# A change to a kernel

A Trainium2 kernel in Tile for eight cores. Each change is traced through the code before it is run; then its result is given, and at the end why.

## The inputs

From the reference program:

~~~python
D_MODEL = 2048
BATCH = 1
SEQ = 256
DEPTH = 1
GRID_W = 64
CTX_LEN = 256
EPS = 1e-6
N_BRANCH = 3
N_MOD = 6
N_HEADS = 16
N_KV_HEADS = 4
HEAD_DIM = 128
GROUP = N_HEADS // N_KV_HEADS
ROPE_PAIRS = HEAD_DIM // 4
ROPE_THETA = 10000.0
Q_BLOCK = 128
Q_WIDTH = N_HEADS * HEAD_DIM
KV_WIDTH = N_KV_HEADS * HEAD_DIM
LRU_WIDTH = D_MODEL
LRU_BLOCKS = 16
LRU_BLOCK = LRU_WIDTH // LRU_BLOCKS
LRU_CONV = 4
LRU_C = 8.0
SC_WIDTH = D_MODEL
SC_CONV = 3
PEER_HEADS = 8
PEER_NKEYS = 128
PEER_EXPERTS = PEER_NKEYS * PEER_NKEYS
PEER_QDIM = 256
PEER_TOPK = 16
PEER_BLOCK = 64
IN_SPLITS = (Q_WIDTH, KV_WIDTH, KV_WIDTH, LRU_WIDTH, LRU_WIDTH, SC_WIDTH, SC_WIDTH, SC_WIDTH, N_BRANCH * D_MODEL)
IN_WIDTH = Q_WIDTH + 2 * KV_WIDTH + 2 * LRU_WIDTH + 3 * SC_WIDTH + N_BRANCH * D_MODEL
kernel_name = 'hybrid_dit_gqa_rglru_shortconv_peer'
~~~

The reference program's inputs, by name, type and shape, before any split over the cores:

~~~text
x: bfloat16 [1, 256, 2048]
c: bfloat16 [1, 2048]
ctx: bfloat16 [1, 256, 2048]
c_ctx: bfloat16 [2048]
w_mod: bfloat16 [1, 2048, 12288]
b_mod: bfloat16 [1, 12288]
norm_mix: bfloat16 [1, 2048]
norm_ffn: bfloat16 [1, 2048]
w_in: bfloat16 [1, 2048, 19456]
q_norm: bfloat16 [1, 128]
k_norm: bfloat16 [1, 128]
lru_conv_w: bfloat16 [1, 4, 2048]
lru_conv_b: bfloat16 [1, 2048]
lru_wa: bfloat16 [1, 2, 16, 128, 128]
lru_ba: bfloat16 [1, 2, 2048]
lru_wx: bfloat16 [1, 2, 16, 128, 128]
lru_bx: bfloat16 [1, 2, 2048]
lru_lambda: bfloat16 [1, 2, 2048]
sc_conv_w: bfloat16 [1, 3, 2048]
sc_conv_b: bfloat16 [1, 2048]
w_o_attn: bfloat16 [1, 2048, 2048]
w_o_lru: bfloat16 [1, 2048, 2048]
w_o_sc: bfloat16 [1, 2048, 2048]
w_out: bfloat16 [1, 2048, 2048]
peer_wq: bfloat16 [1, 2048, 2048]
peer_k1: bfloat16 [1, 8, 128, 128]
peer_k2: bfloat16 [1, 8, 128, 128]
peer_u: bfloat16 [1, 16384, 2048]
peer_v: bfloat16 [1, 16384, 2048]
~~~

## The kernel

This version passes the check below. Parts that the changes do not touch are left out, as marked.

~~~python
import numpy as np
import concourse.bass as bass
from concourse import mybir
from concourse.kernels.custom_comms.mesh import (
    tile_mesh_allgather_device,
    tile_mesh_alltoall_device,
)
DT = mybir.dt
F32, F16, BF, U32 = DT.float32, DT.float16, DT.bfloat16, DT.uint32
ACT = mybir.ActivationFunctionType
ALU = mybir.AluOpType
AX = mybir.AxisListType
ALL = ("core_a", "core_b", "hbm")
GROUPS = [list(range(8))]
D = 2048
EPS = 1e-6
NEG = -3.0e38
def input_shard_spec():
    return {
# ... lines 20 to 28 left out
        "w_o_attn": (None, None, ALL),
        "w_o_lru": (None, None, ALL),
        "w_o_sc": (None, None, ALL),
# ... lines 32 to 39 left out
def rope_tables():
    inv = 10000.0 ** (-np.arange(32, dtype=np.float32) / 32)
    t = np.arange(256)
    ang = np.stack([(t // 64)[:, None] * inv, (t % 64)[:, None] * inv], 1).astype(np.float32)
    c, s = np.cos(ang), np.sin(ang)
    cc = np.stack([c, c], 2)
    ss = np.stack([-s, s], 2)
    tab = np.stack([cc, ss], 1).reshape(2, 128, 2, 128)
    return np.ascontiguousarray(tab.transpose(1, 2, 0, 3)).astype(np.float32)
def kernel(tc, ins, outs):
    nc = tc.nc
    ET = mybir.EngineType
    with (
# ... lines 53 to 65 stand in the diff
    ET = mybir.EngineType
    out = outs[0]
    pid = nc.sync.partition_id()
    V, S, P, T = nc.vector, nc.scalar, nc.gpsimd, nc.tensor
    c_rope = nc.inline_tensor(rope_tables(), name="c_rope")
    c_ident = nc.inline_tensor(np.eye(128, dtype=np.float32), name="c_ident")
    c_iota = nc.inline_tensor(np.tile(np.arange(128, dtype=np.float32), (128, 1)), name="c_iota")
    def ps(shape, dtype=F32, name="mm"):
        return pm.tile(shape, dtype, name=name, tag="mm")
    def pst(shape, dtype, name="tp"):
        return pt.tile(shape, dtype, name=name, tag="tp")
    def b8(shape, dtype=BF, name="b8"):
# ... lines 78 to 93 stand in the diff
                in_=view[256 * q : 256 * q + 256, :].rearrange("(k p) n -> p k n", p=128),
            )
        return t
    v128 = lambda ap: ap.rearrange("(k p) -> k p", p=128)
    ident = cst.tile([128, 128], F32, name="ident")
    S.dma_start(out=ident[:], in_=c_ident[:, :])
    rows1 = cst.tile([32, 128], BF, name="rows1")
    nc.sync.dma_start(out=rows1[0:16, :], in_=v128(ins["c"][0]))
    S.dma_start(out=rows1[16:32, :], in_=v128(ins["c_ctx"][:]))
    rows2 = cst.tile([28, 128], BF, name="rows2")
    nc.sync.dma_start(
        out=rows2[0:12, :],
        in_=ins["b_mod"][0].rearrange("(j r k p) -> r j k p", j=6, r=8, k=2)[bass.ds(pid, 1)].rearrange(
# ... lines 107 to 109 left out
    S.dma_start(out=rows2[12:28, :], in_=v128(ins["norm_mix"][0]))
    rows3 = cst.tile([7, 256], BF, name="rows3")
    P.dma_start(out=rows3[0:1, :], in_=ins["norm_ffn"][0:1, :])
    nc.sync.dma_start(
        out=rows3[1:7, :],
        in_=ins["b_mod"][0].rearrange("(j r c) -> r j c", j=6, r=8)[bass.ds(pid, 1)].rearrange("o j c -> (o j) c"),
    )
    rows = cst.tile([32, 128], BF, name="rows")
    smalls = {}
    r0 = 0
    def addrows(key, ap, n):
        nonlocal r0
        P.dma_start(out=rows[r0 : r0 + n, :], in_=ap)
        smalls[key] = r0
        r0 += n
    addrows("lam", ins["lru_lambda"][0].rearrange("w (k p) -> (w k) p", p=128), 4)
    addrows("ba", ins["lru_ba"][0].rearrange("w (k p) -> (w k) p", p=128), 4)
    addrows("bx", ins["lru_bx"][0].rearrange("w (k p) -> (w k) p", p=128), 4)
    addrows("cw", ins["lru_conv_w"][0].rearrange("w (k p) -> (w k) p", p=128), 8)
    addrows("cb", v128(ins["lru_conv_b"][0]), 2)
    addrows("sw", ins["sc_conv_w"][0].rearrange("w (k p) -> (w k) p", p=128), 6)
    addrows("sb", v128(ins["sc_conv_b"][0]), 2)
# ... lines 132 to 139 stand in the diff
        src = (ins["x"] if i < 2 else ins["ctx"])[0, (i % 2) * 128 : (i % 2) * 128 + 128, :]
        for q in range(2):
            nc.sync.dma_start(out=xr[:, q * 1024 : q * 1024 + 1024], in_=src[:, q * 1024 : q * 1024 + 1024])
        xrs.append(xr)
    win = ins["w_in"]
    def wcols(base, name):
        return wchunk(win[0, :, bass.ds(pid * 256 + base, 256)], name)
    kvoff = nc.sync.snap((pid // 2) * 128)
    load_x(0)
    load_x(1)
    load_mod(0)
    load_mod(1)
# ... lines 152 to 154 left out
    idb = cst.tile([128, 128], BF, name="idb")
# ... lines 156 to 162 left out
    colp = pst([128, 32], BF, "colp")
    T.transpose(colp[:], rows1[:], idb[0:32, 0:32])
# ... lines 165 to 168 left out
    V.scalar_tensor_tensor(sil[:], sil[:], 1.0, cc_[:], ALU.add, ALU.mult)
    s16 = cst.tile([128, 16, 2], F16, name="s16")
    V.tensor_scalar(s16[:], sil[:].rearrange("p (l k) -> p k l", l=2), 0.5, None, ALU.mult)
    colp2 = pst([128, 28], BF, "colp2")
    T.transpose(colp2[:], rows2[:], idb[0:28, 0:28])
# ... lines 174 to 185 left out
    def scale_x(i):
        V.tensor_scalar(rst[:, i : i + 1], ssq[:, i : i + 1], 1.0 / D, EPS, ALU.mult, ALU.add)
        P.tensor_tensor(rst[:, i : i + 1], rst[:, i : i + 1], mhalf[:, 0:1], ALU.pow)
        V.tensor_scalar(xns[i][:], xrs[i][:], rst[:, i : i + 1], None, ALU.mult)
    def transpose_x(i):
        for h in range(2):
            tp = pst([128, 8, 128], F16)
            for k in range(8):
                kt = h * 8 + k
                T.transpose(tp[:, k, :], xns[i][:, kt * 128 : kt * 128 + 128], id16[:])
# ... lines 196 to 198 left out
            else:
                S.activation(dst, tp[:], ACT.Copy)
    def modulate(l):
        for k in range(16):
# ... lines 203 to 206 left out
            elif k % 8 == 5 or (k % 4 == 1 and l == 1):
                P.tensor_scalar(h, h, a, b, ALU.mult, ALU.add)
            else:
                V.tensor_scalar(h, h, a, b, ALU.mult, ALU.add)
# ... lines 211 to 216 left out
    mp = ps([128, 2, 2, 2], F32, "mp01")
    def mod_first(j):
        for k in range(16):
            for i in range(2):
                T.matmul(
                    mp[:, j, i, :], wmod[j][:, k, i * 128 : i * 128 + 128], s16[:, k, :],
                    start=(j + k + i == 0), stop=(j + k + i == 17), skip_group_check=True,
# ... lines 224 to 229 left out
    for j in range(2):
        V.tensor_tensor(
            mine[:, :, j, :], mp[:, j, :, :], bm[:, j, :].unsqueeze(2).to_broadcast([128, 2, 2]), ALU.add
        )
    mall = cst.tile([128, 8, 2, 2, 2], F32, name="mall")
    tile_mesh_allgather_device(
# ... lines 236 to 238 left out
        "R p c -> S p R c",
        replica_groups=GROUPS,
    )
    colp3 = pst([128, 32], BF, "colp3")
    T.transpose(colp3[:, 0:r0], rows[0:r0, :], idb[0:r0, 0:r0])
    cols = cst.tile([128, 32], F32, name="cols")
    V.tensor_copy(cols[:, 0:r0], colp3[:, 0:r0])
    own = cst.tile([128, 2, 7], F32, name="own")
    colp4 = pst([128, 2, 8], BF, "colp4")
    for i in range(2):
        T.transpose(colp4[:, i, 0:7], rows3[:, i::2], idb[0:7, 0:7])
    V.tensor_copy(own[:], colp4[:, :, 0:7])
# ... lines 251 to 260 left out
    V.scalar_tensor_tensor(
# ... lines 262 to 264 left out
        nmc.unsqueeze(2).to_broadcast([128, 16, 2]),
        ALU.add,
# ... lines 267 to 273 left out
    V.scalar_tensor_tensor(sp[:, 0], sp[:, 0], 0.0, sp[:, 1], ALU.max, ALU.add)
    V.tensor_scalar(sp[:, 2], sp[:, 0], 4.0, None, ALU.mult)
    V.tensor_scalar(sp[:, 3], sp[:, 0], -4.0, None, ALU.mult)
    wkv = w8([128, 16, 256], BF, "wkv")
    for q in range(8):
        for j in range(2):
            nc.sync.dma_start(
                out=wkv[:, 2 * q : 2 * q + 2, j * 128 : j * 128 + 128],
                in_=win[0, 256 * q : 256 * q + 256, bass.ds(kvoff + (2048 + 512 * j), 128)].rearrange(
# ... lines 283 to 285 left out
    gains = cst.tile([128, 2, 128], BF, name="gains")
    nc.sync.dma_start(out=gains[:, 0, :], in_=ins["q_norm"][0:1, :].to_broadcast([128, 128]))
    nc.sync.dma_start(out=gains[:, 1, :], in_=ins["k_norm"][0:1, :].to_broadcast([128, 128]))
# ... lines 289 to 291 left out
    lw = cst.tile([128, 2, 2, 2, 128], BF, name="lw")
    for g, key in enumerate(("lru_wa", "lru_wx")):
        for d in range(2):
            nc.sync.dma_start(out=lw[:, g, d], in_=ins[key][0, d].rearrange("b c d -> c b d"))
    uTs = [None] * 8
    uns = [None] * 16
    def load_u(e):
        un = n4(BF, "un")
        uns[e] = un
        for q in range(4):
            nc.sync.dma_start(
                out=un[32 * q : 32 * q + 32, :].rearrange("p (e c) -> p e c", e=4),
                in_=ins["peer_u"][0, e * 128 : e * 128 + 128, q * 512 : q * 512 + 512].rearrange(
                    "(e p) c -> p e c", p=32
                ),
# ... lines 307 to 313 stand in the diff
            V.transpose(dst[:, :, 32 * eb : 32 * eb + 32], src[:, eb])
    W = {}
    def load_w(name, base):
# ... lines 317 to 324 stand in the diff
        for k in range(16):
            T.matmul(
                qkv[t][:, 0:256], hT[:, k, t * 128 : t * 128 + 128], wq_[:, k, :],
                start=(k == 0), stop=(k == 15),
            )
    transpose_x(2)
    transpose_x(3)
    modulate(1)
    junk = tmp.tile([128, 128], F32, name="junk")
    vt = cst.tile([128, 4, 128], F16, name="vt")
    qk16 = natp.tile([128, 4, 3, 128], F16, name="qk16", tag="n4")
    def kv_proj(t):
        for k in range(16):
            T.matmul(
# ... lines 339 to 341 left out
    def qk_stat(t):
        for h in (0, 1, 2) if t < 2 else (2,):
            S.activation(junk[:], qkv[t][:, h * 128 : h * 128 + 128], ACT.Square, accum_out=qss[:, t, h : h + 1])
        S.activation(vt[:, t, :], qkv[t][:, 384:512], ACT.Copy)
        V.tensor_scalar(qss[:, t], qss[:, t], 1.0 / 128, EPS, ALU.mult, ALU.add)
        P.tensor_tensor(qss[:, t], qss[:, t], mhalf[:, 0:3], ALU.pow)
    def qk_norm(t):
        if t < 2:
            qn = tmp.tile([128, 3, 128], F32, name="qn")
            ra = tmp.tile([128, 3, 128], F32, name="ra")
            for h in range(3):
                V.scalar_tensor_tensor(
                    qn[:, h], qkv[t][:, h * 128 : h * 128 + 128], qss[:, t, h : h + 1],
                    gains[:, 1 if h == 2 else 0, :], ALU.mult, ALU.mult,
                )
            qv = qn[:].rearrange("p h (a f x) -> p (h a) f x", a=2, f=2)
            rv = ra[:].rearrange("p h (a f x) -> p (h a) f x", a=2, f=2)
            sv = rope[:, 1, t].rearrange("p (a f x) -> p a f x", a=2, f=2)
            for h in range(3):
                for f in range(2):
                    V.tensor_tensor(
                        rv[:, 2 * h : 2 * h + 2, f, :], qv[:, 2 * h : 2 * h + 2, 1 - f, :], sv[:, :, f, :], ALU.mult
                    )
            V.tensor_tensor(qn[:], qn[:], rope[:, 0, t].unsqueeze(1).to_broadcast([128, 3, 128]), ALU.mult)
            V.tensor_tensor(qk16[:, t], qn[:], ra[:], ALU.add)
        else:
            V.scalar_tensor_tensor(
                qk16[:, t, 2], qkv[t][:, 256:384], qss[:, t, 2:3], gains[:, 1, :], ALU.mult, ALU.mult
            )
# ... lines 371 to 389 stand in the diff
        for l in range(2):
            for k in range(16):
                T.matmul(
                    a[:, l * 256 : l * 256 + 256], wl[:, k, i * 128 : i * 128 + 128], hTs[l][:, k, :],
# ... lines 394 to 401 stand in the diff
        uc = tmp.tile([128, 2, 256], F32, name="uc")
        V.tensor_scalar(uc[:], lp[:, :, 0:256], col("cw", i), col("cb", i), ALU.mult, ALU.add)
# ... lines 404 to 412 stand in the diff
        za = ps([128, 512], F32, "za")
# ... lines 414 to 428 stand in the diff
        qp = pst([128, 2, 256], F16, "qp")
        for h in range(2):
            for t in range(2):
                T.transpose(qp[:, h, t * 128 : t * 128 + 128], qk16[:, t, h, :], id16[:])
        V.tensor_copy(qT[:], qp[:])
        kp = pst([128, 512], F16, "kp")
        for t in range(4):
            T.transpose(kp[:, t * 128 : t * 128 + 128], qk16[:, t, 2, :], id16[:])
        S.activation(kTa[:], kp[:], ACT.Copy)
# ... lines 438 to 442 left out
    def scores(h, t):
        q = h * 2 + t
        s = ps([128, 512], F32, "s")
        T.matmul(s[:], qT[:, h, t * 128 : t * 128 + 128], kTa[:], start=True, stop=True)
        V.tensor_reduce(mx[:, q, 0:1], s[:], AX.X, ALU.max)
        V.tensor_scalar(mx[:, q, 1:2], mx[:, q, 0:1], -sc_, None, ALU.mult)
        p16 = p16s[q] = tmp.tile([128, 512], F16, name="p16")
# ... lines 450 to 453 left out
    def p_transpose(h, t):
        if t == 0:
            pTs[h] = tmp.tile([128, 4, 256], F16, name="pT")
        pp = pst([128, 4, 128], F16, "pp")
        for k in range(4):
            T.transpose(pp[:, k, :], p16s[h * 2 + t][:, k * 128 : k * 128 + 128], id16[:])
        V.tensor_copy(pTs[h][:, :, t * 128 : t * 128 + 128], pp[:])
    def attend(h):
        o = ps([128, 256], F32, "o")
        for k in range(4):
            T.matmul(o[:], vt[:, k, :], pTs[h][:, k, :], start=(k == 0), stop=(k == 3))
        S.activation(attT[:, h, :], o[:], ACT.Copy, scale=2.0 ** -7)
    def gather(dst, src, stream):
        tile_mesh_allgather_device(
            tc, dst[:].rearrange("p (r c) t -> p r c t", r=8), src[:], "R p c t -> S p R c t",
            replica_groups=GROUPS, stream=stream,
        )
    def proj_mm(w, name):
        a = ps([128, 2, 256], F32, name)
        for i in range(2):
            for k in range(16):
                T.matmul(a[:, i, :], w[:, k, i * 128 : i * 128 + 128], hT[:, k, :], start=(k == 0), stop=(k == 15))
# ... lines 476 to 530 stand in the diff
            S.activation(tt4[:, j], tt4[:, j], ACT.Sqrt, scale=0.25)
    hh = {}
    def recur(d, i):
        j = 2 * d + i
        V.tensor_tensor(tt4[:, j], tt4[:, j], ti4[:, j], ALU.mult)
        h_ = hh[d, i] = tmp.tile([128, 512], F32, name="hh")
        a, t = aa4[:, j], tt4[:, j]
        if d == 0:
            V.tensor_tensor_scan(h_[:, 256:512], a[:, 256:512], t[:, 256:512], 0.0, ALU.mult, ALU.add)
            V.tensor_tensor_scan(h_[:, 0:256], a[:, 0:256], t[:, 0:256], h_[:, 511:512], ALU.mult, ALU.add)
        else:
            V.tensor_tensor_scan(h_[:, ::-1], a[:, ::-1], t[:, ::-1], 0.0, ALU.mult, ALU.add)
# ... lines 543 to 551 stand in the diff
    for i in range(2):
        recur(0, i)
        recur(1, i)
        V.tensor_tensor(hl[:, i], hh[0, i][:, 0:256], hh[1, i][:, 0:256], ALU.add)
    V.scalar_tensor_tensor(lruT[:], hl[:], 2.0 ** -7, gg[:], ALU.mult, ALU.mult)
    lruA = b8([128, 16, 256], F16, "lruA")
    gather(lruA, lruT, "lru")
    iota = cst.tile([128, 128], F32, name="iota")
    nc.sync.dma_start(out=iota[:], in_=c_iota[:, :])
    kk = cst.tile([128, 2, 128], BF, name="kk")
    nc.sync.dma_start(out=kk[:, 0, :], in_=ins["peer_k1"][0, 0])
# ... lines 563 to 568 stand in the diff
        t = tmp.tile([128, 2, 256], F32, name="gt")
        S.activation(t[:], a[:], ACT.Tanh, scale=0.5)
        gt.append(t)
    mo = cst.tile([128, 4, 2], F32, name="mo")
    def mod_late(j):
        mp2 = pst([128, 2], F32, "mp2")
        for i in range(2):
            for k in range(16):
                T.matmul(
                    mp2[:, i : i + 1], wmod[j][:, k, i::2], s16[:, k, 0:1],
# ... lines 579 to 619 stand in the diff
    def gather_half(dst, src, t, stream):
        tile_mesh_allgather_device(
            tc, dst[:, t].rearrange("p (r c) t -> p r c t", c=2), src[:],
# ... lines 623 to 630 stand in the diff
                    T.matmul(
                        a[:, i, :], w[:, k, i * 128 : i * 128 + 128], src[:, k, tok[t]],
# ... lines 633 to 642 stand in the diff
        for t in range(2):
            T.transpose(xtp[:, i, t * 128 : t * 128 + 128], xown[:, t, i::2], idb[:])
    V.tensor_copy(xTo[:], xtp[:])
    kT = cst.tile([128, 2, 128], BF, name="kT")
    ktp = pst([128, 2, 128], BF, "ktp")
    for w in range(2):
        T.transpose(ktp[:, w, :], kk[:, w, :], idb[:])
    V.tensor_copy(kT[:], ktp[:])
    sh16 = cst.tile([128, 16], F16, name="sh16")
    V.tensor_copy(sh16[:], sha[:])
    qbp = pst([128, 2], F32, "qbp")
    for i in range(2):
        for k in range(16):
            T.matmul(
                qbp[:, i : i + 1], wpq[:, k, i * 128 : i * 128 + 128], sh16[:, k : k + 1],
                start=(k == 0), stop=(k == 15),
# ... lines 659 to 672 stand in the diff
    hown = [cst.tile([128, 2, 128], F16, name=f"hown{t}") for t in range(2)]
    hsh = [cst.tile([128, 2, 128], F16, name=f"hsh{t}") for t in range(2)]
    sqm = cst.tile([128, 2], F32, name="sqm")
    sqa = cst.tile([128, 2, 8], F32, name="sqa")
    r2 = cst.tile([128, 2], F32, name="r2")
    rbs = cst.tile([128, 2, 128], F32, name="rbs")
    q16 = cst.tile([128, 2, 256], F16, name="q16")
    rbp = {}
    def z_half(t):
        z = ps([128, 2, 128], F32, "z")
        for i in range(2):
            for k in range(16):
                T.matmul(z[:, i, :], wo[:, k, i::2], YA[:, t, k, :], start=(k == 0), stop=(k == 15))
        for i in range(2):
            V.scalar_tensor_tensor(x2[:, i, tok[t]], z[:, i, :], m2c[:, i : i + 1], xTo[:, i, tok[t]], ALU.mult, ALU.add)
        for i in range(2):
            V.tensor_scalar(hown[t][:, i], x2[:, i, tok[t]], a2c[:, i : i + 1], None, ALU.mult)
        gather_half(hA, hown[t], t, f"h{t}")
        sq = tmp.tile([128, 2, 128], F32, name="sq")
        S.activation(sq[:], x2[:, :, tok[t]], ACT.Square)
        sqp = pst([128, 1], F32, "sqp")
        for i in range(2):
            T.matmul(sqp[:], sq[:, i, :], ones[:], start=(i == 0), stop=(i == 1))
        V.tensor_copy(sqm[:, t : t + 1], sqp[:])
        tile_mesh_allgather_device(
            tc, sqa[:, t, :].unsqueeze(2), sqm[:, t : t + 1], "R p c -> S p R c",
            replica_groups=GROUPS, stream=("att", "sc")[t],
        )
    def rstd_half(t):
        V.tensor_reduce(r2[:, t : t + 1], sqa[:, t, :], AX.X, ALU.add)
        V.tensor_scalar(r2[:, t : t + 1], r2[:, t : t + 1], 2.0 ** -10 / D, EPS * 2.0 ** -10, ALU.mult, ALU.add)
        P.tensor_tensor(r2[:, t : t + 1], r2[:, t : t + 1], mhalf[:, 0:1], ALU.pow)
        r2b = tmp.tile([128, 128], F32, name="r2b")
        V.tensor_copy(r2b[:], r2[:, t : t + 1].to_broadcast([128, 128]))
        rb = pst([128, 128], F32, "rb")
        T.matmul(rb[:], r2b[:], ident[:], start=True, stop=True)
        hf = tmp.tile([128, 2, 128], F32, name="hf")
        for i in range(2):
            V.scalar_tensor_tensor(hf[:, i], x2[:, i, tok[t]], a2c[:, i : i + 1], rb[:], ALU.mult, ALU.mult)
            V.tensor_scalar(hsh[t][:, i], hf[:, i], mo[:, 1, i : i + 1], None, ALU.add)
        S.activation(rbs[:, t], rb[:], ACT.Copy)
        tile_mesh_allgather_device(
            tc, hP[:, t].rearrange("p (s c) t -> p s c t", s=8), hsh[t][:],
# ... lines 716 to 722 stand in the diff
            for k in range(16):
                T.matmul(
                    pq[:, i, :], wpq[:, k, i * 128 : i * 128 + 128], hA[:, t, k, :],
                    start=(k == 0), stop=(k == 15),
                )
        return pq
    def q_half(t, pq):
        qf = tmp.tile([128, 2, 128], F32, name="qf")
        V.tensor_tensor(qf[:], pq[:], rbs[:, t].unsqueeze(1).to_broadcast([128, 2, 128]), ALU.mult)
        for i in range(2):
            S.activation(q16[:, i, tok[t]], qf[:, i], ACT.Identity, bias=qb[:, i : i + 1])
        sp_ = ps([128, 2, 128], F32, "sp_")
        for w in range(2):
            T.matmul(sp_[:, w, :], q16[:, w, tok[t]], kT[:, w, :], start=True, stop=True)
# ... lines 737 to 750 stand in the diff
    pos = cst.tile([128, 2, 16], U32, name="pos")
    gs = cst.tile([128, 2, 4], F32, name="gs")
    ge = cst.tile([128, 2, 3, 16], F32, name="ge")
    rt = cst.tile([128, 2, 3, 16], F16, name="rt")
    io3 = b8([128, 128, 8], F16, "io3")
    def top16(vals, idx, src, scratch):
        V.max(vals[:, 0:8], src)
        V.max_index(idx[:, 0:8], vals[:, 0:8], src)
        V.match_replace(scratch, vals[:, 0:8], src, NEG)
        V.max(vals[:, 8:16], scratch)
        V.max_index(idx[:, 8:16], vals[:, 8:16], scratch)
    def route(t):
        ss = sss[t]
        s2 = tmp.tile([128, 256], F32, name="s2")
        for w in range(2):
            top16(v16[:, t, w], ix[:, t, w], ss[:, w, :], s2[:, 0:128])
        cand = tmp.tile([128, 16, 16], F32, name="cand")
        V.tensor_tensor(
            cand[:],
            v16[:, t, 0, :].unsqueeze(2).to_broadcast([128, 16, 16]),
            v16[:, t, 1, :].unsqueeze(1).to_broadcast([128, 16, 16]),
            ALU.add,
# ... lines 773 to 775 left out
    def gate_tanh(t):
        S.activation(ge[:, t, 0], vc[:, t], ACT.Tanh, bias=gs[:, t, 0:1], scale=0.5)
    def gate_norm(t):
        V.tensor_scalar(ge[:, t, 1], ge[:, t, 0], -1.0, 1.0, ALU.mult, ALU.add)
        V.reciprocal(ge[:, t, 1], ge[:, t, 1])
        V.scalar_tensor_tensor(ge[:, t, 2], ge[:, t, 0], 1.0, ge[:, t, 1], ALU.add, ALU.mult)
        V.tensor_reduce(gs[:, t, 1:2], ge[:, t, 2], AX.X, ALU.add)
        V.reciprocal(gs[:, t, 2:3], gs[:, t, 1:2])
        V.tensor_scalar(rt[:, t, 2, :], ge[:, t, 2], gs[:, t, 2:3], None, ALU.mult)
# ... lines 785 to 807 stand in the diff
        i = e % 2
        a = ps([128, 2, 128], F32, "act")
        for k in range(16):
            T.matmul(
# ... lines 812 to 820 stand in the diff
                nc.sync.dma_start(
                    out=v[:, i, q * 1024 : q * 1024 + 1024],
# ... lines 823 to 847 stand in the diff
            T.transpose(rtp[:, y, t * 128 : t * 128 + 128], rt[:, t, y, :], id16[:])
    rts = cst.tile([16, 3, 256], F16, name="rts")
    V.tensor_copy(rts[:], rtp[:])
    RT = cst.tile([128, 3, 32], F16, name="RT")
# ... lines 852 to 866 stand in the diff
    Ws = b8([128, 128, 32], F16, "Ws")
    ohs = []
    def one_hots(h):
# ... lines 870 to 876 stand in the diff
    def w_build(t4):
        wp = ps([128, 4, 128], F32, "wp")
        o0, o1 = ohs[t4 // 2]
        for q in range(4):
            t = (t4 % 2) * 4 + q
            T.matmul(wp[:, q, :], o1[:, :, t], o0[:, :, t], start=True, stop=True)
        S.activation(Ws[:, :, t4 * 4 : t4 * 4 + 4].rearrange("p i t -> p t i"), wp[:], ACT.Copy)
    one_hots(0)
    one_hots(1)
    trans_u(12)
    trans_u(13)
    u_mm(11)
    u_mm(12)
# ... lines 890 to 893 left out
    trans_u(14)
    trans_u(15)
    u_mm(13)
# ... lines 897 to 899 left out
    tile_mesh_alltoall_device(
# ... lines 901 to 903 left out
        replica_groups=GROUPS, stream="sc",
    )
    u_mm(14)
    u_mm(15)
    for e in range(16):
        V.tensor_tensor(
            AT[:, e, :].rearrange("p (r t) -> p r t", r=8),
            AT[:, e, :].rearrange("p (r t) -> p r t", r=8),
            Wr[:, :, e, :],
            ALU.mult,
        )
    def finish(t0, n, ob):
        op = pst([128, 256], BF, "op")
        for i in range(2):
            T.transpose(op[0:n, i * 128 : i * 128 + 128], ob[:, i, :], idb[:])
        fin = tmp.tile([128, 256], BF, name="fin")
        V.tensor_copy(
            fin[0:n].rearrange("t (p i) -> t i p", i=2), op[0:n].rearrange("t (i p) -> t i p", i=2)
# ... lines 922 to 928 stand in the diff
        ro = tmp.tile([128, 2, n], F32, name="ro")
        V.tensor_reduce(ro[:].rearrange("p i t -> p (i t)"), por[:].rearrange("p r c -> p c r"), AX.X, ALU.add)
        ob = tmp.tile([128, 2, n], BF, name="ob")
        for i in range(2):
            V.scalar_tensor_tensor(
                ob[:, i], ro[:, i], mo[:, 3, i : i + 1], x2[:, i, t0 : t0 + n], ALU.mult, ALU.add
# ... lines 935 to 952 stand in the diff
                S.activation(pob[:, 2 * s2_ : 2 * s2_ + 2], a[:], ACT.Copy)
            if s2_ == 1 and pend is not None:
                ob = reduce_out(*pend)
            if s2_ == 2 and pend is not None:
                finish(pend[0], pend[1], ob)
        por = b8([128, 8, 2 * n], BF, "por")
        tile_mesh_alltoall_device(tc, por[:], pob[:].rearrange("p s i t -> p s (i t)"), replica_groups=GROUPS)
        pend = (t0, n, por)
    ob = reduce_out(*pend)
    finish(pend[0], pend[1], ob)
~~~

## The check

Each version is built for the chip and then run in the instruction-level simulator with its race detector on. The run must end, and the outputs must be finite and agree with the reference within bounds. A version can fail by a data race, a semaphore race, a deadlock, NaN or inf, wrong values, a read of memory that it has not written, or a refusal by the build. The simulator fills memory that was never written with NaN and refuses most reads of bytes that still belong to an earlier tile. Tile gives a tile its slot at its first write; tiles of one tag take their slots in the order in which the code first writes them, while other ready work may be reordered; a deadlock over slots is found when the kernel is built.

## Change 1, to the kernel above

~~~diff
--- before.py
+++ after.py
@@ -53,13 +53,13 @@
         tc.sbuf_pool(name="cst", bufs=1) as cst,
         tc.sbuf_pool(name="wp", bufs=5) as wpool,
         tc.sbuf_pool(name="ap", bufs=5) as apool,
-        tc.sbuf_pool(name="uv", bufs=7) as uvpool,
+        tc.sbuf_pool(name="uv", bufs=1) as uvpool,
         tc.sbuf_pool(name="nat", bufs=4) as natp,
         tc.sbuf_pool(name="tmp", bufs=10) as tmpp,
         tc.psum_pool(name="pm", bufs=6) as pm,
         tc.psum_pool(name="pt", bufs=2) as pt,
     ):
-        with tc.manual_schedule(engines={ET.PE, ET.SP, ET.Activation, ET.DVE}):
+        with tc.manual_schedule(engines={ET.PE, ET.SP, ET.Activation, ET.DVE, ET.Pool}):
             body(tc, ins, outs, cst, wpool, apool, uvpool, natp, tmpp, pm, pt)
 def body(tc, ins, outs, cst, wpool, apool, uvpool, natp, tmpp, pm, pt):
     nc = tc.nc
@@ -78,16 +78,16 @@
         return apool.tile(shape, dtype, name=name, tag="b8")
     def w8(shape, dtype=BF, name="w8"):
         return wpool.tile(shape, dtype, name=name, tag="w8")
-    def uv8(shape, dtype=BF, name="uv8"):
-        return uvpool.tile(shape, dtype, name=name, tag="uv8")
+    def uv8(slot, shape, dtype=BF, name="uv8"):
+        return uvpool.tile(shape, dtype, name=name, tag=f"uv{slot}")
     def n4(dtype, name="n4"):
         return natp.tile([128, D], dtype, name=name, tag="n4")
     class tmp:
         @staticmethod
         def tile(shape, dtype, name="t2", **_):
             return tmpp.tile(shape, dtype, name=name, tag="t2")
-    def wchunk(view, name):
-        t = w8([128, 16, 256], BF, name)
+    def wchunk(view, name, slot=None):
+        t = w8([128, 16, 256], BF, name) if slot is None else uv8(slot, [128, 16, 256], BF, name)
         for q in range(8):
             nc.sync.dma_start(
                 out=t[:, 2 * q : 2 * q + 2, :],
@@ -132,8 +132,8 @@
     def col(key, k=0):
         return cols[:, smalls[key] + k : smalls[key] + k + 1]
     wmod = {}
-    def load_mod(j):
-        wmod[j] = wchunk(ins["w_mod"][0, :, bass.ds(pid * 256 + j * 2048, 256)], f"wm{j}")
+    def load_mod(j, slot=None):
+        wmod[j] = wchunk(ins["w_mod"][0, :, bass.ds(pid * 256 + j * 2048, 256)], f"wm{j}", slot)
     xrs = []
     def load_x(i):
         xr = n4(BF, f"x{i}")
@@ -307,7 +307,7 @@
             )
     def trans_u(e):
         if e % 2 == 0:
-            uTs[e // 2] = uv8([128, 8, 256], F32, "uT")
+            uTs[e // 2] = uv8((5, 6, 0, 1, 2, 4, 3, 5)[e // 2], [128, 8, 256], F32, "uT")
         dst = uTs[e // 2][:, :, (e % 2) * 128 : (e % 2) * 128 + 128]
         src = uns[e][:].bitcast(F32).rearrange("p (e h s j) -> p e s h j", e=4, h=2, s=8)
         for eb in range(4):
@@ -317,8 +317,8 @@
         W[name] = wcols(base, "w" + name)
     load_u(0)
     load_w("cg", 9216)
+    load_w("ux", 11264)
     load_u(1)
-    load_w("ux", 11264)
     load_w("bg", 7168)
     qkv = [ps([128, 512], F32, "qkv") for _ in range(4)]
     for t in range(2):
@@ -371,19 +371,19 @@
     kv_proj(0)
     qk_stat(0)
     kv_proj(1)
+    qk_stat(1)
     trans_u(0)
     qk_norm(0)
-    qk_stat(1)
     kv_proj(2)
     kv_proj(3)
-    trans_u(1)
-    qk_norm(1)
     qk_stat(2)
     qk_stat(3)
+    qk_norm(1)
+    load_mod(2, 3)
+    load_w("lg", 5120)
     load_u(2)
-    load_w("lg", 5120)
-    load_u(3)
     load_w("g0", 13312)
+    load_mod(3, 4)
     u16 = tmp.tile([128, 2, 2, 256], F16, name="u16")
     def l_proj(i):
         a = ps([128, 512], F32, "lps")
@@ -394,8 +394,8 @@
                     start=(k == 0), stop=(k == 15),
                 )
         lp = tmp.tile([128, 2, 259], F32, name="lp")
-        V.memset(lp[:, :, 0:2], 0.0)
-        V.memset(lp[:, :, 258:259], 0.0)
+        P.memset(lp[:, :, 0:2], 0.0)
+        P.memset(lp[:, :, 258:259], 0.0)
         S.activation(lp[:, :, 2:258], a[:].rearrange("p (s t) -> p s t", s=2), ACT.Copy)
         return lp
     def l_conv(i, lp):
@@ -404,9 +404,10 @@
         for w in (1, 2, 3):
             dst = u16[:, i] if w == 3 else uc[:]
             V.scalar_tensor_tensor(dst, lp[:, :, w : w + 256], col("cw", 2 * w + i), uc[:], ALU.mult, ALU.add)
-    aa4 = uv8([128, 4, 512], F32, "aa4")
-    tt4 = uv8([128, 4, 512], F32, "tt4")
-    ti4 = uv8([128, 4, 512], F32, "ti4")
+    aa4 = uv8(0, [128, 4, 512], F32, "aa4")
+    tt4 = uv8(1, [128, 4, 512], F32, "tt4")
+    ti4 = uv8(2, [128, 4, 512], F32, "ti4")
+    lth = {}
     def lru_gates(d, i):
         j = d * 2 + i
         uf = u16[:, i].rearrange("p s t -> p (s t)")
@@ -414,15 +415,19 @@
         T.matmul(za[:], lw[:, 0, d, i, :], uf, start=True, stop=True)
         zx = ps([128, 512], F32, "zx")
         T.matmul(zx[:], lw[:, 1, d, i, :], uf, start=True, stop=True)
-        th = tmp.tile([128, 512], F32, name="th")
+        th = lth[j] = tmp.tile([128, 512], F32, name="th")
         aa, tt, ti = aa4[:, j], tt4[:, j], ti4[:, j]
         S.activation(th[:], za[:], ACT.Tanh, bias=hba[:, j : j + 1], scale=0.5)
         S.activation(ti, zx[:], ACT.Tanh, bias=hba[:, 4 + j : 5 + j], scale=0.5)
         S.activation(aa, th[:], ACT.Exp, bias=sp[:, 3, j : j + 1], scale=sp[:, 3, j : j + 1])
         S.activation(tt, th[:], ACT.Tanh, bias=sp[:, 2, j : j + 1], scale=sp[:, 2, j : j + 1])
         S.activation(th[:], aa, ACT.Square)
+    def lru_drive(d, i):
+        j = d * 2 + i
+        uf = u16[:, i].rearrange("p s t -> p (s t)")
+        tt, ti = tt4[:, j], ti4[:, j]
         V.scalar_tensor_tensor(ti, ti, 1.0, uf, ALU.add, ALU.mult)
-        V.scalar_tensor_tensor(tt, th[:], 1.0, tt, ALU.add, ALU.mult)
+        V.scalar_tensor_tensor(tt, lth[j][:], 1.0, tt, ALU.add, ALU.mult)
     qT = cst.tile([128, 2, 256], F16, name="qT")
     kTa = cst.tile([128, 512], F16, name="kTa")
     def qk_transpose():
@@ -476,55 +481,57 @@
         return a
     def short_conv():
         cup = tmp.tile([128, 2, 258], F32, name="cup")
-        V.memset(cup[:, :, 0:1], 0.0)
-        V.memset(cup[:, :, 257:258], 0.0)
+        P.memset(cup[:, :, 0:1], 0.0)
+        P.memset(cup[:, :, 257:258], 0.0)
         V.tensor_tensor(cup[:, :, 1:257], ux[:], cgs[:], ALU.mult)
         cv = tmp.tile([128, 2, 256], F32, name="cv")
         for i in range(2):
-            V.tensor_scalar(cv[:, i], cup[:, i, 0:256], col("sw", i), col("sb", i), ALU.mult, ALU.add)
+            P.tensor_scalar(cv[:, i], cup[:, i, 0:256], col("sw", i), col("sb", i), ALU.mult, ALU.add)
             for w in (1, 2):
-                V.scalar_tensor_tensor(
+                P.scalar_tensor_tensor(
                     cv[:, i], cup[:, i, w : w + 256], col("sw", 2 * w + i), cv[:, i], ALU.mult, ALU.add
                 )
         return cv
     lp0 = l_proj(0)
+    l_conv(0, lp0)
     qk_norm(2)
     qk_norm(3)
-    l_conv(0, lp0)
     lp1 = l_proj(1)
     lru_gates(0, 0)
+    l_conv(1, lp1)
+    cg = proj_mm(W["cg"], "cg")
+    trans_u(1)
     qk_transpose()
+    cgs = tmp.tile([128, 2, 256], F32, name="cgs")
+    S.activation(cgs[:], cg[:], ACT.Copy)
+    lru_drive(0, 0)
+    lru_gates(1, 0)
     scores(0, 0)
     scores(0, 1)
-    l_conv(1, lp1)
-    lru_gates(1, 0)
+    lru_drive(1, 0)
+    lru_gates(0, 1)
+    ux = proj_mm(W["ux"], "ux")
     p_norm(0)
     p_norm(1)
-    cg = proj_mm(W["cg"], "cg")
-    cgs = tmp.tile([128, 2, 256], F32, name="cgs")
-    S.activation(cgs[:], cg[:], ACT.Copy)
     scores(1, 0)
     scores(1, 1)
-    lru_gates(0, 1)
+    load_w("g1", 15360)
+    load_w("g2", 17408)
+    lru_drive(0, 1)
+    lru_gates(1, 1)
+    p_transpose(0, 0)
+    p_transpose(0, 1)
+    cv = short_conv()
+    bg = proj_mm(W["bg"], "bg")
     p_norm(2)
     p_norm(3)
-    trans_u(2)
-    ux = proj_mm(W["ux"], "ux")
-    p_transpose(0, 0)
-    p_transpose(0, 1)
-    lru_gates(1, 1)
-    cv = short_conv()
-    bg = proj_mm(W["bg"], "bg")
+    lru_drive(1, 1)
     p_transpose(1, 0)
     p_transpose(1, 1)
-    trans_u(3)
     scT = cst.tile([128, 2, 256], F16, name="scT")
     V.scalar_tensor_tensor(scT[:], cv[:], 2.0 ** -7, bg[:], ALU.mult, ALU.mult)
     scA = b8([128, 16, 256], F16, "scA")
     gather(scA, scT, "sc")
-    load_w("g1", 15360)
-    load_mod(2)
-    load_w("g2", 17408)
     for i in range(2):
         for d in range(2):
             j = 2 * d + i
@@ -543,9 +550,11 @@
     lruT = cst.tile([128, 2, 256], F16, name="lruT")
     gg = tmp.tile([128, 2, 256], F32, name="gg")
     hl = tmp.tile([128, 2, 256], F32, name="hl")
-    lg = proj_mm(W["lg"], "lg")
     attend(0)
     attend(1)
+    w_at = wchunk(ins["w_o_attn"][0], "w_o_attn")
+    w_sc = wchunk(ins["w_o_sc"][0], "w_o_sc")
+    lg = proj_mm(W["lg"], "lg")
     attA = b8([128, 16, 256], F16, "attA")
     gather(attA, attT, "att")
     S.activation(gg[:], lg[:], ACT.Gelu_apprx_tanh)
@@ -563,6 +572,7 @@
     nc.sync.dma_start(out=kk[:, 1, :], in_=ins["peer_k2"][0, 0])
     iob = cst.tile([128, 128], F16, name="iob")
     V.tensor_copy(iob[:], iota[:])
+    trans_u(2)
     gt = []
     def gate(n):
         a = proj_mm(W[n], n)
@@ -579,41 +589,35 @@
                     start=(k == 0), stop=(k == 15),
                 )
         V.tensor_tensor(mo[:, j - 2], mp2[:], own[:, :, j + 1], ALU.add)
-    load_mod(3)
+    load_u(3)
+    w_lr = wchunk(ins["w_o_lru"][0], "w_o_lru")
     gate("g0")
-    load_mod(4)
+    mod_late(2)
     gate("g1")
-    w_sc = wchunk(ins["w_o_sc"][0], "w_o_sc")
-    mod_late(2)
-    gate("g2")
-    w_at = wchunk(ins["w_o_attn"][0], "w_o_attn")
     mod_late(3)
     sha = cst.tile([128, 16], F32, name="sha")
     tile_mesh_allgather_device(
         tc, sha[:].rearrange("p (r c) -> p r c", r=8), mo[:, 1], "R p c -> S p R c",
         replica_groups=GROUPS, stream="att",
     )
-    w_lr = wchunk(ins["w_o_lru"][0], "w_o_lru")
-    mod_late(4)
-    a2c = cst.tile([128, 2], F32, name="a2c")
-    V.tensor_scalar(a2c[:], mo[:, 2], 1.0, 2.0 ** -5, ALU.add, ALU.mult)
-    V.tensor_tensor(a2c[:], a2c[:], own[:, :, 0], ALU.mult)
-    m2c = cst.tile([128, 2], F32, name="m2c")
-    V.tensor_scalar(m2c[:], mo[:, 0], 64.0, None, ALU.mult)
-    xown = cst.tile([128, 2, 256], BF, name="xown")
-    nc.sync.dma_start(
-        out=xown[:], in_=ins["x"][0, :, bass.ds(pid * 256, 256)].rearrange("(t p) c -> p t c", p=128)
-    )
+    gate("g2")
+    trans_u(3)
     wo = wchunk(ins["w_out"][0], "w_out")
+    load_mod(4, 3)
     wpq = w8([128, 16, 256], BF, "wpq")
     for q in range(8):
         nc.sync.dma_start(
             out=wpq[:, 2 * q : 2 * q + 2, :].rearrange("p i n -> p (i n)"),
             in_=ins["peer_wq"][0, 256 * q : 256 * q + 256, :].rearrange("(p i) n -> p (i n)", i=2),
         )
-    load_mod(5)
+    xown = cst.tile([128, 2, 256], BF, name="xown")
+    nc.sync.dma_start(
+        out=xown[:], in_=ins["x"][0, :, bass.ds(pid * 256, 256)].rearrange("(t p) c -> p t c", p=128)
+    )
     load_u(4)
     load_u(5)
+    a2c = cst.tile([128, 2], F32, name="a2c")
+    m2c = cst.tile([128, 2], F32, name="m2c")
     tok = [slice(0, 128), slice(128, 256)]
     YT = [cst.tile([128, 2, 128], F16, name=f"YT{t}") for t in range(2)]
     YA = b8([128, 2, 16, 128], F16, "YA")
@@ -623,8 +627,7 @@
             "R p c t -> S p R c t", replica_groups=GROUPS, stream=stream,
         )
     for t in range(2):
-        pos_ = []
-        for w, src, g in ((w_sc, scA, 2), (w_at, attA, 0), (w_lr, lruA, 1)):
+        for w, src, g in ((w_at, attA, 0), (w_sc, scA, 2), (w_lr, lruA, 1)):
             a = ps([128, 2, 128], F32, "po")
             for i in range(2):
                 for k in range(16):
@@ -633,10 +636,15 @@
                         start=(k == 0), stop=(k == 15),
                     )
             V.scalar_tensor_tensor(gt[g][:, :, tok[t]], gt[g][:, :, tok[t]], 1.0, a[:], ALU.add, ALU.mult)
-            if g == 0:
+            if g == 2:
                 V.tensor_tensor(gt[0][:, :, tok[t]], gt[0][:, :, tok[t]], gt[2][:, :, tok[t]], ALU.add)
         V.tensor_tensor(YT[t][:], gt[0][:, :, tok[t]], gt[1][:, :, tok[t]], ALU.add)
         gather_half(YA, YT[t], t, f"h{t}")
+        if t == 0:
+            mod_late(4)
+            V.tensor_scalar(a2c[:], mo[:, 2], 1.0, 2.0 ** -5, ALU.add, ALU.mult)
+            V.tensor_tensor(a2c[:], a2c[:], own[:, :, 0], ALU.mult)
+            V.tensor_scalar(m2c[:], mo[:, 0], 64.0, None, ALU.mult)
     xTo = cst.tile([128, 2, 256], F32, name="xTo")
     xtp = pst([128, 2, 256], BF, "xtp")
     for i in range(2):
@@ -659,14 +667,12 @@
             )
     qb = cst.tile([128, 2], F32, name="qb")
     V.tensor_copy(qb[:], qbp[:])
-    mod_late(5)
     trans_u(4)
-    trans_u(5)
-    fence = cst.tile([1, 16], F16, name="fence")
-    nc.sync.dma_start(out=fence[0:1, 0:8], in_=YA[0:1, 1, 15, 0:8])
     load_u(6)
     load_u(7)
-    load_u(8)
+    fence = cst.tile([1, 32], F16, name="fence")
+    def hold(ap, i):
+        nc.sync.dma_start(out=fence[0:1, 8 * i : 8 * i + 8], in_=ap)
     x2 = cst.tile([128, 2, 256], F32, name="x2")
     hA = b8([128, 2, 16, 128], F16, "hA")
     hP = b8([128, 2, 16, 128], F16, "hP")
@@ -716,7 +722,12 @@
             "R (s j) c t -> S (R j) s c t", {"j": 16}, replica_groups=GROUPS, stream=f"h{t}",
         )
     z_half(0)
+    trans_u(5)
+    hold(hA[0:1, 0, 15, 0:8], 0)
+    load_mod(5)
+    load_u(8)
     z_half(1)
+    trans_u(6)
     def pq_half(t):
         pq = ps([128, 2, 128], F32, "pq")
         for i in range(2):
@@ -737,14 +748,17 @@
         ss = tmp.tile([128, 2, 128], F32, name="ss")
         S.activation(ss[:], sp_[:], ACT.Copy)
         return ss
+    mod_late(5)
+    hold(hA[0:1, 1, 15, 0:8], 1)
+    load_u(9)
     pqs = [pq_half(0)]
     rstd_half(0)
     pqs.append(pq_half(1))
+    sss = [q_half(0, pqs[0])]
+    trans_u(7)
     rstd_half(1)
-    sss = [q_half(t, pqs[t]) for t in range(2)]
-    trans_u(6)
-    trans_u(7)
-    nc.sync.dma_start(out=fence[0:1, 8:16], in_=hP[0:1, 1, 15, 0:8])
+    sss.append(q_half(1, pqs[1]))
+    hold(hP[0:1, 1, 15, 0:8], 2)
     v16 = cst.tile([128, 2, 2, 16], F32, name="v16")
     ix = cst.tile([128, 2, 2, 16], U32, name="ix")
     vc = cst.tile([128, 2, 16], F32, name="vc")
@@ -785,23 +799,25 @@
     pab = cst.tile([128, 2, 2, 16], U32, name="pab")
     paf = cst.tile([128, 4, 16], F32, name="paf")
     ixf = cst.tile([128, 4, 16], F32, name="ixf")
-    def decode(t):
+    eqs = {}
+    def decode(t, E):
         V.tensor_scalar(pab[:, t, 0, :], pos[:, t], 4, None, ALU.arith_shift_right)
         V.tensor_scalar(pab[:, t, 1, :], pos[:, t], 15, None, ALU.bitwise_and)
         V.tensor_copy(paf[:, 2 * t : 2 * t + 2], pab[:, t])
         V.tensor_copy(ixf[:, 2 * t : 2 * t + 2], ix[:, t])
-        eq = tmp.tile([128, 2, 16, 16], F32, name="eq")
-        V.tensor_tensor(
+        eq = eqs[t] = tmp.tile([128, 2, 16, 16], F32, name="eq")
+        E.tensor_tensor(
             eq[:],
             paf[:, 2 * t : 2 * t + 2].unsqueeze(3).to_broadcast([128, 2, 16, 16]),
             iota[:, 0:16].unsqueeze(1).unsqueeze(1).to_broadcast([128, 2, 16, 16]),
             ALU.is_equal,
         )
-        V.tensor_tensor(
+        E.tensor_tensor(
             eq[:], eq[:], ixf[:, 2 * t : 2 * t + 2].unsqueeze(2).to_broadcast([128, 2, 16, 16]), ALU.mult
         )
+    def decode_sum(t):
         with nc.allow_low_precision("indices up to 127 are exact in float16"):
-            V.tensor_reduce(rt[:, t, 0:2, :], eq[:], AX.X, ALU.add)
+            V.tensor_reduce(rt[:, t, 0:2, :], eqs[t][:], AX.X, ALU.add)
     AT = b8([128, 16, 256], BF, "AT")
     def u_mm(e):
         u = uTs[e // 2][:].bitcast(BF).rearrange("p j (e b) -> p j e b", b=2)
@@ -812,9 +828,18 @@
                 a[:], u[:, k // 2, i * 128 : i * 128 + 128, k % 2], hP[:, :, k, :], start=(k == 0), stop=(k == 15),
             )
         S.activation(AT[:, e, :], a[:].rearrange("p h t -> p (h t)"), ACT.Gelu_apprx_tanh)
+    def u_half(e, t):
+        u = uTs[e // 2][:].bitcast(BF).rearrange("p j (e b) -> p j e b", b=2)
+        i = e % 2
+        a = ps([128, 128], F32, "acth")
+        for k in range(16):
+            T.matmul(
+                a[:], u[:, k // 2, i * 128 : i * 128 + 128, k % 2], hP[:, t, k, :], start=(k == 0), stop=(k == 15),
+            )
+        S.activation(AT[:, e, tok[t]], a[:], ACT.Gelu_apprx_tanh)
     vts = []
     def load_v(e2):
-        v = (w8 if e2 < 5 else uv8)([128, 2, D], BF, "v")
+        v = w8([128, 2, D], BF, "v") if e2 < 5 else uv8((6, 0, 1)[e2 - 5], [128, 2, D], BF, "v")
         for i in range(2):
             e = e2 * 2 + i
             for q in range(2):
@@ -823,25 +848,34 @@
                     in_=ins["peer_v"][0, e * 128 : e * 128 + 128, q * 1024 : q * 1024 + 1024],
                 )
         vts.append(v)
-    load_u(9)
+    load_v(0)
+    load_u(10)
+    load_v(1)
+    load_u(11)
+    load_v(2)
+    for e in range(3):
+        u_half(e, 0)
+    for e in range(3):
+        u_half(e, 1)
     route(0)
-    u_mm(0)
-    u_mm(1)
-    u_mm(2)
+    decode(0, P)
     gate_tanh(0)
+    trans_u(8)
     route(1)
     gate_norm(0)
+    decode_sum(0)
     u_mm(3)
     u_mm(4)
+    gate_tanh(1)
+    decode(1, V)
+    gate_norm(1)
+    decode_sum(1)
+    for e in range(12, 16):
+        load_u(e)
+        load_v(e // 2 - 3) if e % 2 == 0 else None
     u_mm(5)
-    gate_tanh(1)
-    decode(0)
-    gate_norm(1)
-    decode(1)
-    for e in range(10, 16):
-        load_u(e)
-        load_v((e - 10) // 2) if e % 2 == 0 else None
     u_mm(6)
+    u_mm(7)
     rtp = pst([16, 3, 256], F16, "rtp")
     for t in range(2):
         for y in range(3):
@@ -852,15 +886,12 @@
     tile_mesh_alltoall_device(
         tc, RT[:], rts[:], "R k y (S t) -> S (R k) y t", replica_groups=GROUPS, stream="att"
     )
-    for e in range(8, 12):
+    V.tensor_copy(io3[:], iota[:].unsqueeze(2).to_broadcast([128, 128, 8]))
+    for e in range(9, 12):
         trans_u(e)
-    V.tensor_copy(io3[:], iota[:].unsqueeze(2).to_broadcast([128, 128, 8]))
-    u_mm(7)
     u_mm(8)
     u_mm(9)
     u_mm(10)
-    load_v(3)
-    load_v(4)
     load_v(5)
     load_v(6)
     load_v(7)
@@ -870,7 +901,7 @@
         o0 = tmp.tile([128, 128, 8], F16, name="o0")
         o1 = tmp.tile([128, 128, 8], F16, name="o1")
         bc = lambda y: RT[:, y, 8 * h : 8 * h + 8].unsqueeze(1).to_broadcast([128, 128, 8])
-        V.tensor_tensor(o1[:], io3[:], bc(1), ALU.is_equal)
+        (V if h < 2 else P).tensor_tensor(o1[:], io3[:], bc(1), ALU.is_equal)
         V.tensor_tensor(o0[:], io3[:], bc(0), ALU.is_equal)
         V.tensor_tensor(o0[:], o0[:], bc(2), ALU.mult)
         ohs.append((o0, o1))
@@ -922,7 +953,7 @@
         )
         fa = b8([128, 8, 256], BF, "fa")
         tile_mesh_allgather_device(
-            tc, fa[0:n], fin[0:n], "R p c -> S p R c", replica_groups=GROUPS, stream=f"h{t0 // 16 % 2}"
+            tc, fa[0:n], fin[0:n], "R p c -> S p R c", replica_groups=GROUPS, stream="h0" if t0 == 112 else "h1"
         )
         nc.sync.dma_start(out=out[0, t0 : t0 + n, :].rearrange("p (r c) -> p r c", r=8), in_=fa[0:n])
     def reduce_out(t0, n, por):
@@ -935,18 +966,21 @@
             )
         return ob
     pend = None
-    for t0, n in ((0, 112), (112, 80), (192, 64)):
+    for t0, n in ((0, 112), (112, 96), (208, 48)):
         pob = b8([128, 8, 2, n], BF, "pob")
         for s2_ in range(4):
             a = ps([128, 2, 2, n], F32, "vo")
-            for si in range(2):
-                for i in range(2):
-                    d = 256 * (2 * s2_ + si) + i
-                    for e in range(16):
-                        T.matmul(
-                            a[:, si, i, :], vts[e // 2][:, e % 2, d : d + 255 : 2],
-                            AT[:, e, t0 : t0 + n], start=(e == 0), stop=(e == 15),
-                        )
+            four = [(si, i) for si in range(2) for i in range(2)]
+            if t0 == 0 and s2_ == 0:
+                order = [(si, i, e) for e in range(16) for si, i in four]
+            else:
+                order = [(si, i, e) for si, i in four for e in range(16)]
+            for m, (si, i, e) in enumerate(order):
+                d = 256 * (2 * s2_ + si) + i
+                T.matmul(
+                    a[:, si, i, :], vts[e // 2][:, e % 2, d : d + 255 : 2], AT[:, e, t0 : t0 + n],
+                    start=(m == 0), stop=(m == 63), skip_group_check=True,
+                )
             if s2_ % 2 == 0:
                 V.tensor_copy(pob[:, 2 * s2_ : 2 * s2_ + 2], a[:])
             else:
~~~

### Trace

1. Hunks in order.
 - Pools: `uv` goes from bufs=7 under one tag to bufs=1 under tags `uv0` to `uv6`; Pool joins the manual schedule.
 - `uv8`, `wchunk`, `load_mod`, `trans_u` take a slot.
 - The `ux` load goes before `load_u(1)`; `qk_stat`, `trans_u`, `load_mod(2, 3)`, `load_mod(3, 4)` and `load_u` move.
 - `lp` and `cup` memsets and the short convolution go to Pool; `lru_drive` is split from `lru_gates`.
 - Projections, attention steps, loads, `mod_late` and the `po` order move.
 - `fence` grows to 32 elements with three `hold` DMAs.
 - `decode` splits and may use Pool; `u_half` writes halves of AT; v and u loads move.
 - `o1` goes to Pool for h >= 2; fin streams, output chunks and the `vo` accumulation order change.

2. Are the seven uv tags as large as before? uT is 8*256*4 = 8192 bytes, a weight chunk 16*256*2 = 8192, aa4 4*512*4 = 8192, v 2*2048*2 = 8192. Seven times 8 KiB equals the old pool.

3. With one buffer per tag, each next owner needs the former one finished; here that stands earlier in code order.
 - uv0: aa4, uT2 (trans 4, 5), v6. `trans_u(4)` follows all `recur`; `load_v(6)` follows `u_mm(5)`.
 - uv1: tt4, uT3, v7. `trans_u(6)` follows recur; `load_v(7)` follows `u_mm(7)`.
 - uv2: ti4, uT4, with `trans_u(8)` after recur.
 - uv3: wm2, wm4, uT6. `load_mod(4, 3)` follows `mod_late(2)`; `trans_u(12)` follows `mod_late(4)`.
 - uv4: wm3, uT5, with `trans_u(10)` after `mod_late(3)`.
 - uv5: uT0, uT7, with `trans_u(14)` after `u_half(1, 1)`.
 - uv6: uT1, v5, with `load_v(5)` after `u_mm(3)`.
 Every wait points backward in the code.

4. Can the four n4 slots lock? The visible owners after the x tiles are un0, un1, qk16, un2. At `load_u(2)`, un1 and qk16 are live (`trans_u(0)` is done), so three are held. `load_u(3)` follows `trans_u(2)`. By `load_u(4)` transposes 0 to 3 and `qk_transpose` are done. `load_u(6)` and `load_u(7)` follow `trans_u(4)`: un5, un6, un7. `load_u(8)` follows `trans_u(5)`: 6, 7, 8. `load_u(9)` follows `trans_u(6)`. `load_u(10)` and `load_u(11)` make 8, 9, 10, 11, exactly four. `load_u(12)` follows `trans_u(8)`.

5. `load_u(13)` is the forward case: it needs un9, freed by `trans_u(9)`, which is later in code. SP then stalls with `load_u(14)`, `load_v(4)` and `load_u(15)` behind it. Does DVE need any of that to reach `trans_u(9)`? Before it stand `rts` from `rtp`, fed by rt, and `io3`, fed by iota. PE does `u_mm(5)` to `u_mm(7)`, whose uT tiles were transposed already. The RT all-to-all could stand behind SP, but neither `io3` nor `trans_u(9..11)` reads RT. DVE advances and frees un9, un10, un11, so the stall ends.

6. The w8 tag, five slots: visible order is cg, ux, bg, lg, g0, g1, g2, w_at, w_sc, w_lr, wo, wpq, wm5, v0 to v4. g1 needs cg and g2 needs ux, both projected before those loads. w_at needs bg. w_sc needs lg, whose projection stands after the load; lg's data was queued earlier and that projection needs nothing later on SP, so it runs. w_lr needs g0, whose gate follows likewise with its data loaded. wo needs g1, already used; wpq needs g2, already used. wm5 needs w_at, v0 w_sc, v1 w_lr, v2 wo, v3 wpq, v4 wm5, all finished earlier. The first owners are partly in omitted lines and are not guessed.

7. tmp has ten slots and Pool is now first writer of lp and cup. Live counts: at lp1, u16 and lp1; at th(1,0), u16, cgs, th; after the first two p16, five; after `lru_drive(1, 0)` and th(0,1), five; p16 2 and 3 bring seven; th(1,1) after `lru_drive(0, 1)` seven; pT0 eight, then six as p16 0 and 1 end; cup and cv eight. Never ten, and Pool's order follows the code.

8. Is the split LRU data right? `lru_gates` leaves tanh in ti and tt and the square in `lth[j]`; `lru_drive` reads exactly those with u16[:, i]. `l_conv(1, lp1)` precedes `lru_gates(0, 1)`. All four drives precede the Sqrt loop. tt, ti and th are tracked by Tile across ACT and DVE.

9. Operands of the steps moved to Pool: cup, cv, cols, lp, paf, iota, ixf, eq, io3, RT and o1 are all SBUF; ux, which is PSUM, is still read by `V.tensor_tensor(cup...)`. The PSUM page's ban on GpSimd is thus respected. Successive Pool steps on cv and eq stay in the same partitions, so the GPSIMD page's hazard between cores does not arise. Whether `P.scalar_tensor_tensor` is accepted the Trainium skill does not say; its operands are a tensor, a [128,1] F32 pointer and a tensor, and nothing printed forbids them.

10. Moved reads. `mod_late(4)` runs at t == 0, before a2c and m2c, which read mo[:, 2] and mo[:, 0]; `z_half` comes later. `mod_late(5)` follows its load and precedes `reduce_out`. In the po loop gt[0] and then gt[2] are scaled before `g == 2` adds them. `q_half(0, ...)` follows `rstd_half(0)`, which writes rbs[:, 0]. `decode_sum(t)` and `gate_norm(t)` fill rt before `rtp`.

11. `hold` i = 0, 1, 2 writes fence 0:8, 8:16, 16:24 within 32. hA[0:1, 0, 15] is written by the gather in `z_half(0)`, half 1 by `z_half(1)`, hP half 1 by `rstd_half(1)`. Each hold follows its writer, and those gathers need nothing behind the hold: wo and wpq are earlier on SP. The row grows by 32 bytes; the cst total cannot be formed.

12. `u_half` covers e = 0..2, t = 0 and 1, so all of AT[:, 0..2] is written; `u_mm` covers 3 to 15 once each. Its PSUM tile is 512 bytes.

13. Does `start=(m == 0)` sum correctly? The tile is 2*2*112*4 = 1792 bytes, one bank. In the first block e = 0 issues (0,0), (0,1), (1,0), (1,1); the first clears the bank's bits, the other three find them clear and overwrite. At m = 4 the bits are set and it adds; m = 63 ends (1,1) at e = 15. With groups outermost, m = 16 also meets clear bits. The PSUM page names this idiom, with disjoint columns, as sound. Chunks 0+112, 112+96 and 208+48 cover 256; the last two use 1536 and 768 bytes.

14. Fin streams are h1, h0, h1, separate per neighbouring chunk; the earlier code alternated too. The helper's bodies are not printed, so its semaphores rest unjudged.

15. Forecast: a pass. The riskiest access is `load_u(13)` taking un9's slot ahead of `trans_u(9)`; it closes with `for e in range(9, 12): trans_u(e)`, reached without SP. Left over are Pool's operand acceptance and Pool's fixed order around the mesh helpers.

Verdict before the run: it passes the check (chance of passing: 82 in 100).

### Result

The version was refused by the build.

~~~text
ValueError: I-994: Engine Pool is invalid for TensorScalarPtr instruction. Must be DVE. A scalar_tensor_tensor runs only on the Vector engine (DVE), and the compiler refuses the program. Use nc.vector.scalar_tensor_tensor
~~~

## Trying a fix

The message names engine Pool and an instruction that must be on DVE: a `scalar_tensor_tensor` runs only on the Vector engine. The only printed Pool call of that name stands in `short_conv`, in `for w in (1, 2):`, so it is built four times, twice for each `i`. The change turned its `V` into `P`; the build refuses the program before anything runs. Steps 9 and 15 left this acceptance open. The repair is to put these two taps on an engine that has the instruction. The fused call on `V` is the working kernel's own line and needs no scratch tile. The memsets and the first tap `P.tensor_scalar` can stay on Pool, since `modulate` already uses that call there. The other printed Pool calls moved by the change are memsets and `tensor_tensor`, not this instruction.

~~~diff
--- before.py
+++ after.py
@@ -489,5 +489,5 @@
             P.tensor_scalar(cv[:, i], cup[:, i, 0:256], col("sw", i), col("sb", i), ALU.mult, ALU.add)
             for w in (1, 2):
-                P.scalar_tensor_tensor(
+                V.scalar_tensor_tensor(
                     cv[:, i], cup[:, i, w : w + 256], col("sw", 2 * w + i), cv[:, i], ALU.mult, ALU.add
                 )
~~~

No printed `scalar_tensor_tensor` remains on Pool, so this refusal should end. DVE writes the `cup` product, Pool writes the first tap into `cv`, and DVE adds the other two: every wait points backward in the code, and no tile is added to the ten `tmp` slots. A second fault may have been hidden, most likely Pool's fixed order around the mesh helpers, the `is_equal` steps on Pool, or the slot waits behind `load_u(13)`. A pass remains likelier than not. Chance of passing: 76 in 100.

The patched version was refused by the build.

~~~text
AssertionError: tensor_tensor on nc.gpsimd: is_equal with in0 dt.float32, in1 dt.float32 and out dt.float32 has no Pool-engine datapath: with a floating-point out the Pool engine runs only pow, or add, subtract and mult on floating-point inputs (neuron-cc: NCC_IBIR766 "the Pool engine only supports pow/add/subtract/mult for float TensorTensor", or NCC_IXCG966 / NCC_IXCG083 when in0 is a 32- or 64-bit integer); use nc.vector.tensor_tensor
~~~

### A second try, on top of the first

The first fault is gone, and another that it hid now shows. The message refuses a `tensor_tensor` with `is_equal` on nc.gpsimd, both inputs and the output float32: with a floating-point output Pool runs only pow, add, subtract and mult. All three dtypes match `decode(0, P)`, where the change made the compare of `paf` with `iota` an `E.tensor_tensor` into `eq`. `decode(1, V)` is unaffected. The same slip stands in `one_hots`, where `(V if h < 2 else P)` compares float16 `io3` with `bc(1)` for `h >= 2`; that would be refused next. Both compares go to DVE here. The second step of `decode` is a mult of float32 tensors, which Pool is allowed, so it stays on `E`, and the split into `decode` and `decode_sum` stays.

~~~diff
--- before.py
+++ after.py
@@ -807,5 +807,5 @@
         V.tensor_copy(ixf[:, 2 * t : 2 * t + 2], ix[:, t])
         eq = eqs[t] = tmp.tile([128, 2, 16, 16], F32, name="eq")
-        E.tensor_tensor(
+        V.tensor_tensor(
             eq[:],
             paf[:, 2 * t : 2 * t + 2].unsqueeze(3).to_broadcast([128, 2, 16, 16]),
@@ -902,5 +902,5 @@
         o1 = tmp.tile([128, 128, 8], F16, name="o1")
         bc = lambda y: RT[:, y, 8 * h : 8 * h + 8].unsqueeze(1).to_broadcast([128, 128, 8])
-        (V if h < 2 else P).tensor_tensor(o1[:], io3[:], bc(1), ALU.is_equal)
+        V.tensor_tensor(o1[:], io3[:], bc(1), ALU.is_equal)
         V.tensor_tensor(o0[:], io3[:], bc(0), ALU.is_equal)
         V.tensor_tensor(o0[:], o0[:], bc(2), ALU.mult)
~~~

After the patch the printed Pool `tensor_tensor` calls are pow and one mult, all on float32, so neither compare can be refused. DVE writes `eq`, Pool multiplies it in place, and `decode_sum(0)` reads it later on DVE; no tile is added and each wait points backward. The remaining risks are those the build had not reached: Pool's fixed order around the mesh helpers, and the slots of `n4` with SP waiting at `load_u(13)`. A pass is likelier than not. Chance of passing: 77 in 100.

The patched version passed the check.

The pass confirms that with the tap call and both compares back on `V` the build accepts the rest and the check finds nothing more; the patched version was not run on a chip. The patch cures both faults for the check. It gives up the last two taps on Pool, the `eq` compare and the `o1` compares for `h >= 2`; the `eq` mult of `decode(0, P)` stays there. The `one_hots` edit was not tested alone, so its need rests on the rule in the second message. The printed calls are only `one_hots(0)` and `one_hots(1)`, which used `V` already; that `o1` would be refused next rests also on calls with `h >= 2` in left-out lines, which the 32 columns of `Ws` and `ohs[t4 // 2]` suggest.

## Why change 1 failed

The refusals turn on the pairing of engine and operation, whatever the operands' memory or order. The first message's rule is that a `scalar_tensor_tensor` runs only on the Vector engine. The second's is that a Pool `tensor_tensor` with a floating-point output cannot compare. Before the change the taps in `short_conv` and the `is_equal` steps in `decode` and `one_hots` all stood on `V`, and that engine choice protected them.

On a chip. The build refuses this version, so no program exists and nothing reaches a chip.

The trace in hindsight. Step 9 reached the deciding line and let it go. It wrote that "nothing printed forbids them" and step 15 still forecast a pass, with Pool's acceptance only "Left over". For `eq` and `o1` it checked memory, and for `eq` also partitions, and did not ask whether Pool has `is_equal`. That the operands lie in SBUF settles legality of memory; legality of the operation on the engine stayed open.

The code gave a clue. The kernel before the change uses Pool for `P.tensor_scalar` and for `P.tensor_tensor` with `ALU.pow`, yet its printed `scalar_tensor_tensor` calls and its printed `is_equal` steps go to `V`. The diff introduced pairings with no precedent, and this should have lowered 82 sharply.

The byte counts in steps 2 and 13 hold when recounted. They have no bearing on the refusals.

To carry over. When a change moves an instruction from the Vector engine to Pool, check that Pool has this kind of instruction with this ALU operation and these dtypes, as well as that its operands avoid PSUM: `tensor_scalar` and a float32 `mult` built there, while `scalar_tensor_tensor` and a float32 `is_equal` were refused.
